# A change to a kernel

A Trainium2 kernel in raw Bass. Each change is traced through the code before it is run; then its result is given, and at the end why.

## The inputs

From the reference program:

~~~python
D_MODEL = 1024
BATCH = 1
SEQ = 256
DEPTH = 1
MOBA_HEADS = 8
MOBA_HEAD_DIM = 64
MOBA_BLOCK = 256
MOBA_TOPK = 3
MOBA_Q_CHUNK = 32
GLA_HEADS = 4
GLA_DK = D_MODEL // 2 // GLA_HEADS
GLA_DV = D_MODEL // GLA_HEADS
GLA_GATE_RANK = 16
GLA_GATE_TAU = 16.0
GLA_CHUNK = 64
T5_BUCKETS = 32
T5_MAX_DIST = 128
D_FF = 4 * D_MODEL
EPS = 1e-6
MOBA_WIDTH = MOBA_HEADS * MOBA_HEAD_DIM
GLA_K_WIDTH = GLA_HEADS * GLA_DK
GLA_V_WIDTH = GLA_HEADS * GLA_DV
IN_SPLIT_SIZES = (MOBA_WIDTH, MOBA_WIDTH, MOBA_WIDTH,
                  GLA_K_WIDTH, GLA_K_WIDTH, GLA_V_WIDTH, GLA_GATE_RANK, GLA_V_WIDTH,
                  D_MODEL, D_MODEL)
IN_SPLIT_POINTS = tuple(sum(IN_SPLIT_SIZES[:i + 1]) for i in range(len(IN_SPLIT_SIZES) - 1))
D_IN = sum(IN_SPLIT_SIZES)
DEPTH_2 = 2
N_EVEN = (DEPTH_2 + 1) // 2
N_ODD = DEPTH_2 // 2
RMS_EPS = 1e-6
LN_EPS = 1e-5
W_A = D_MODEL
CONV_K = 31
A_GROUPS = 8
H_B = 4
DQK_B = D_MODEL // (2 * H_B)
DV_B = D_MODEL // H_B
W_B = H_B * DV_B
def setup_inputs(seed=0):
    out = dict(first_inputs(seed))
    for name, value in second_inputs(seed + 1).items():
        if name != "x":
            out[name + "_2"] = value
    return out
def setup_inputs(seed=0):
    import zlib
    import numpy as np
    out = dict(_drawn_inputs(seed))
    spreads = {}
    factors = {'moba_q_norm_g': 5.94,
     'moba_k_norm_g': 7.471,
     'even_conv_b_2': 3.439,
     'even_gn_b_2': 6.295,
     'even_hn_g_2': 2.911,
     'odd_g_q_2': 8.0,
     'odd_g_kv_2': 4.124}
    for name, (base, spread) in spreads.items():
        noise = np.random.default_rng([zlib.crc32(name.encode()), seed]).standard_normal(out[name].shape)
        drawn = base * np.exp(spread * noise) if base else spread * noise
        out[name] = jnp.asarray(drawn.astype(out[name].dtype))
    for name, factor in factors.items():
        out[name] = (out[name] * factor).astype(out[name].dtype)
    return out
~~~

## The kernel

This version passes the check below. Parts that the changes do not touch are left out, as marked.

~~~python
import math
from contextlib import ExitStack
import concourse.bass as bass
from concourse import mybir
F32 = mybir.dt.float32
F32R = mybir.dt.float32r
I32 = mybir.dt.int32
ALU = mybir.AluOpType
ACT = mybir.ActivationFunctionType
AX = mybir.AxisListType
P = 128
TOK = 256
NT = TOK // P
# ... lines 14 to 16 left out
UNIT = 1024
RAW, SPLIT = 4, 5
# ... lines 19 to 23 left out
VEC_ROWS = {}
VEC_LOADS = [("gbias", "gla_gate_bias"), ("gout", "gla_out_norm_g"), ("norm2", "norm2_g"),
# ... lines 26 to 28 left out
    at = 0
    for name, n in named:
        VEC_ROWS[name] = (at, n)
# ... lines 32 to 35 left out
def program(nc, A, out):
    ctx = ExitStack()
    with ctx:
# ... lines 39 to 41 left out
        def sem(name):
            if name not in sems:
                sems[name] = ctx.enter_context(nc.semaphore(name))
            return sems[name]
        w_in, e_in, o_in = A["w_in"][0], A["even_w_in_2"][0], A["odd_w_in_2"][0]
        CH, UN, CI = [], [], {}
        def chunk(name, w, n0, nn, kts, acts, part=None):
# ... lines 49 to 53 left out
            units = []
            k = ks[0]
            while k <= ks[-1]:
                nk = 1 if len(UN) < 8 else min(per, ks[-1] + 1 - k)
# ... lines 58 to 62 left out
        def chunk_heads(name, w, h0, kts, acts, per):
            CI[name] = len(CH)
            units = [len(UN) + i for i in range(4 // per)]
# ... lines 66 to 68 left out
        for name, n0 in [("mq", 0), ("mk", 512), ("mv", 1024)]:
            chunk(name, w_in, n0, 512, 8, "n1")
        chunk("glow", w_in, 3328, 272, 8, "n1")
        for name, n0 in [("gq", 1536), ("gk", 2048), ("gv0", 2560), ("gv1", 3072),
                         ("go0", 3600), ("go1", 4112), ("gm0", 4624), ("gm1", 5136),
                         ("gg0", 5648), ("gg1", 6160)]:
# ... lines 75 to 78 left out
        for part in (range(0, 4), range(4, 8)):
# ... lines 80 to 144 left out
        whi = [sb(f"whi{i}", [P, UNIT], F32R) for i in range(SPLIT)]
        wlo = [sb(f"wlo{i}", [P, UNIT], F32R) for i in range(SPLIT)]
# ... lines 147 to 149 left out
        a_both = sb("a_both", [P, 2, 8, TOK], F32R)
        a_hi, a_lo = a_both[:, 0], a_both[:, 1]
# ... lines 152 to 154 left out
        vec_in, vec = sb("vec_in", [P, P]), sb("vec", [P, P])
# ... lines 156 to 169 left out
        GXH, GXL = [sb(f"GX{i}", [P, 4, P], F32R, c=c1b) for i in range(2)]
# ... lines 171 to 174 left out
        QKT = sb("QKT", [P, 2, 4, TOK], c=c1)
# ... lines 176 to 180 left out
        GAH, GAL = [sb(f"GA{i}", [P, NT, 4, P], F32R, c=c1t) for i in range(2)]
# ... lines 182 to 211 left out
        PTQ = PT[:, :].rearrange("p (q b) k -> p q b k", b=3)
# ... lines 213 to 221 left out
        if STAGES >= 2:
# ... lines 223 to 261 left out
            DWL = sb("DWL", [P, 4, 2, 384], F32R, c=c3l)
# ... lines 263 to 345 left out
        def aux_done(e, key):
            if key[0] == "u":
                e.wait_ge(sem("u_lo"), key[1] + 1)
                return
            i = PLACE[key]
            e.wait_ge(sem(f"aux_free{i % 4}"), i // 4 + 1)
        def acc_wait(e, c, t):
            if t == 0:
                e.wait_ge(sem("tile0_done"), CI[c] + 1)
            else:
                e.wait_ge(sem("units_used"), CH[CI[c]]["units"][-1] + 1)
        def acc_of(c, t):
            return acc[2 * (CI[c] % 2) + t][:, 0:CH[CI[c]]["nn"]]
        def acc_free(ins, c):
            ins.then_inc(sem(f"acc_free{CI[c] % 2}"), 1)
        def acc_done(e, c, t):
            e.wait_ge(sem(f"acc_free{CI[c] % 2}"), 2 * (CI[c] // 2) + t + 1)
        def joined_bank(e, n, m):
            if m < 2:
                acc_wait(e, f"up{n}", m)
                return acc[2 * (CI[f"up{n}"] % 2) + m]
            aux_wait(e, ("up", n, m - 2))
# ... lines 368 to 375 left out
        def lo_wait(e, u):
            if u in BY_POOL:
                e.wait_ge(sem("lo_done_pool"), BY_POOL.index(u) + 1)
            else:
                e.wait_ge(sem("lo_done"), u + 1 - sum(v < u for v in BY_POOL))
# ... lines 381 to 388 left out
        def w_view(buf, u):
            _, _, nk, _, nn = UN[u]
            return buf[:, 0:nk * nn]
        WHERE = {"n1": (a_hi, a_lo, 0), "mix": (a_hi, a_lo, 0), "n2": (a_hi, a_lo, 0), "en": (a_hi, a_lo, 0),
# ... lines 393 to 395 left out
        def act_tile(name, k):
            if name == "ey":
                name, k = ("ea", k) if k < 8 else ("eh", k - 8)
            if name == "oy":
                name, k = ("yc", k) if k < 8 else ("yd", k - 8)
            key = ("tr", name, k // 2)
            if name == "u":
                key = ("u", k // 2)
                return (b_hi[:, k], b_lo[:, k], key) if k < 12 else (u_hi[:, k - 12], u_lo[:, k - 12], key)
            if name == "eh":
                if k < 4:
                    return b_hi[:, 8 + k], b_lo[:, 8 + k], key
                return e_hi[:, k - 4], e_lo[:, k - 4], key
            if name == "on":
                key = ("on", k // 2)
            if name == "n1" and k < 2:
                key = ("n1a", k)
            hi, lo, o = WHERE[name]
            return hi[:, o + k], lo[:, o + k], key
# ... lines 415 to 417 left out
        OUT_PARTS = ((slice(0, 512), slice(512, 1024)), (slice(0, 512), slice(512, 832), slice(832, 1024)))
        block = ctx.enter_context(nc.Block())
        @block.sync
        def _(sp):
            def load_input(n):
                cs = (slice(0, P), slice(P, 2 * P), slice(2 * P, 512), slice(512, 1024))[n]
                sp.dma_start(H[:, :, cs], A["x"][0].rearrange("(t p) d -> p t d", p=P)[:, :, cs]
                             ).then_inc(sem(f"x_in{n}"), 16)
            load_input(0)
            for u, (w, k, nk, n0, nn) in enumerate(UN):
                if u in X_BEFORE:
                    load_input(X_BEFORE.index(u) + 1)
                if u >= 8:
                    lo_wait(sp, u - RAW if u >= 8 + RAW else u - 8)
                dst = raw[slot(u)][:, 0:nk * nn]
                if len(w.shape) == 2:
                    dst = dst.rearrange("p (k n) -> p k n", k=nk)
                    src = w[k * P:(k + nk) * P, n0:n0 + nn].rearrange("(k p) n -> p k n", p=P)
                else:
                    d = w.shape[2]
                    dst = dst.rearrange("p (k h d) -> p k h d", k=nk, d=d)
                    for i in range(nk - 1):
                        sp.dma_start(dst[:, i], w[(k + i) * P:(k + i + 1) * P, n0 // d:(n0 + nn) // d]
                                     ).then_inc(sem(f"raw_in{slot(u)}"), 16)
                    dst, src = dst[:, nk - 1], w[(k + nk - 1) * P:(k + nk) * P, n0 // d:(n0 + nn) // d]
                sp.dma_start(dst, src).then_inc(sem(f"raw_in{slot(u)}"), 16)
            for i, (t, cs) in enumerate([(0, cs) for cs in OUT_PARTS[0]] + [(1, cs) for cs in OUT_PARTS[1]]):
# ... lines 445 to 449 left out
        def _(pool):
            chain = Chain(pool, "pool_chain")
            pool.memset(n1g_in[:, :], 0.0).then_inc(sem("n1g_zero"), 1)
            pool.memset(vec_in[:, :], 0.0).then_inc(sem("vec_zero"), 1)
# ... lines 454 to 456 left out
            pool.wait_ge(sem("vec_zero"), 1)
            chain(pool.memset(t5x[:, :], NEG))
            pool.wait_ge(sem("x_in2"), 16)
            pool.dma_start(t5x[0:32, :], A["t5_bias"]).then_inc(sem("t5_in"), 16)
            pool.dma_start(onehot, A["onehot"]).then_inc(sem("t5_in"), 16)
            for a in range(2):
                cs = slice(256 * a, 256 * a + 256)
                pool.dma_start(gup[32 * a:32 * a + 16, cs], A["gla_gate_up"][0][:, cs]).then_inc(sem("gup_in"), 16)
            for name, key in VEC_LOADS[0::2]:
                r, n = VEC_ROWS[name]
                pool.dma_start(vec_in[r:r + n, :], A[key][0].rearrange("(r c) -> r c", c=P)).then_inc(sem("vec_in_pool"), 16)
            pool.wait_ge(sem("t5_in"), 32)
            pool.tensor_copy(ONEHOT, onehot).then_inc(sem("onehot"), 1)
            aux_done(pool, ("bias",))
            pool.dma_start(A["skew"][:, 0], bias_rows).then_inc(sem("bias_out"), 16)
            pool.wait_ge(sem("bias_out"), 16)
            for a in range(2):
                src = bass.AP(tensor=A["skew"].tensor, offset=A["skew"].offset + 512 * P * a,
                              ap=[[1, P], [1024 * P, 4], [1, TOK]])
                pool.dma_start(B1[:, 4 * a:4 * a + 4], src).then_inc(sem("bias_in"), 16)
            for t in range(NT):
                aux_done(pool, ("ga", t))
                pool.affine_select(out=GA[:, t], in_=GA[:, t], compare_op=ALU.is_ge, fill=0.0, base=0,
                                   pattern=[[0, 4], [1, P]], channel_multiplier=-1).then_inc(sem("ga_masked"), 1)
            if STAGES >= 2:
                pool.wait_ge(sem("units_used"), CH[CI["dn0"]]["units"][0] + 1)
                chain(pool.memset(FT[:, :, :], 0.0))
                chain(pool.memset(FI[:, :, :], 0.0))
                rows = A["dft_s"].rearrange("n (a c) -> n a c", a=2)
                pool.memset(TAPS, 0.0)
                chain(pool.memset(FW, 0.0))
                for g in range(3):
                    pool.dma_start(SOB[TAP_ROWS[g], 0, :], A["even_conv_w_2"][0]).then_inc(sem("wcv_in"), 16)
                    pool.dma_start(SOB[TAP_ROWS[g], 1, 0:256].rearrange("p (a c) -> p a c", a=2), rows[0:31, :, 0:P]
                                   ).then_inc(sem("wcv_in"), 16)
                for j, (p0, r0, n) in enumerate(F_ROWS):
                    pool.dma_start(FT[p0:p0 + n, j].rearrange("p (a c) -> p a c", a=2), rows[r0:r0 + n, :, 0:P]).then_inc(sem("ft_in"), 16)
                odd = A["dft_s"].rearrange("(f two) (a c) -> f two a c", two=2, a=2)
                for j, (p0, m0, n) in enumerate(I_COLS):
# ... lines 496 to 498 left out
                pool.dma_start(gbias[:, :], A["even_b_gate_2"][0].partition_broadcast(P)).then_inc(sem("gbias_in"), 16)
                pool.dma_start(cvb[:, :], A["even_conv_b_2"][0].partition_broadcast(P)).then_inc(sem("cvb_in"), 16)
                for n in range(2):
                    aux_done(pool, ("ws", n))
                    cs = slice(512 * n, 512 * n + 512)
                    pool.dma_start(WS[64:128, 0, cs], WS[0:64, 0, cs]).then_inc(sem("ws_in"), 16)
                    pool.dma_start(WS[0:64, 1, cs], SOB[64:128, 0, cs]).then_inc(sem("ws_in"), 16)
                pool.wait_ge(sem("units_used"), CH[CI["dn1"]]["units"][-1] + 1)
                pool.dma_start(gng[:, :], A["even_gn_g_2"][0].partition_broadcast(P)).then_inc(sem("gn_in"), 16)
                pool.dma_start(gnb[:, :], A["even_gn_b_2"][0].partition_broadcast(P)).then_inc(sem("gn_in"), 16)
                def swap_halves(n):
                    for b in BLOCK_ORDER:
                        aux_done(pool, ("fx", n, b))
                        for a in range(2):
                            own, other = slice(64 * a, 64 * a + 64), slice(64 - 64 * a, 128 - 64 * a)
# ... lines 514 to 516 left out
                pool.dma_start(A["skew"][0, 0:4], flat(RM)).then_inc(sem("rm_out"), 16)
                pool.wait_ge(sem("rm_out"), 16)
                rows = bass.AP(tensor=A["skew"].tensor, offset=A["skew"].offset, ap=[[0, P], [512, 4], [1, 512]])
                pool.dma_start(MB.rearrange("p h d t -> p h (d t)"), rows).then_inc(sem("mb_in"), 16)
# ... lines 521 to 529 left out
                pool.dma_start(post_g, A["even_g_post_2"][0].partition_broadcast(P)).then_inc(sem("post_in"), 16)
            if STAGES >= 3:
                pool.wait_ge(sem("h_out"), 4)
                pool.dma_start(pos_i[:, :], A["positions_2"][0].rearrange("(t p) -> p t", p=P),
                               allow_slow_non_contiguous=True).then_inc(sem("pos_in"), 16)
                pool.dma_start(invf[:, :], A["inv_freq"].partition_broadcast(P)).then_inc(sem("pos_in"), 16)
                pool.dma_start(dft_s[:, :], A["dft_s"].rearrange("(t p) n -> p t n", p=P)).then_inc(sem("dft_in"), 16)
                pool.dma_start(dft_c[:, :], A["dft_c"].rearrange("a p n -> p a n")).then_inc(sem("dft_in"), 16)
                pool.dma_start(post2[:, :], A["odd_g_post_2"][0].partition_broadcast(P)).then_inc(sem("post_in"), 16)
        @block.scalar
        def _(act):
# ... lines 541 to 547 left out
            def pump(c, ahead=SPLIT - 1):
                last = min(CH[CI[c]]["units"][-1] + ahead, len(UN) - 1)
                while at[0] <= last:
                    u = at[0]
                    act.wait_ge(sem(f"raw_in{slot(u)}"), 16 * loads_by(u))
                    if u >= SPLIT:
                        act.wait_ge(sem("units_used"), u - SPLIT + 1)
                    act.activation(w_view(whi[u % SPLIT], u), w_view(raw[slot(u)], u), ACT.Copy
                                   ).then_inc(sem("hi_done"), 1)
                    at[0] += 1
            def split_hi(name, ks, g=None):
                for j in range(ks[0] // 2, (ks[-1] + 2) // 2):
                    key = ("tr", name, j)
                    aux_wait(act, key)
                    for i in range(min(2, ks[-1] + 1 - 2 * j)):
                        hi = act_tile(name, 2 * j + i)[0]
                        if g is None:
                            ins = act.activation(hi, halves(key)[:, i], ACT.Copy)
                        else:
                            ins = act.activation(hi, halves(key)[:, i], ACT.Copy, scale=g(2 * j + i))
                    ins.then_inc(sem("hi_split"), 1)
            def rstd(ap, n, eps=0):
                use("natural_log_exp_and_others")
                chain(act.activation(ap, ap, ACT.Ln, scale=1.0 / n, bias=epsc[0:ap.shape[0], eps:eps + 1]))
                return act.activation(ap, ap, ACT.Exp, scale=-0.5)
            def norm_stats(i, before):
                for t in range(NT):
                    before(t)
                    chain(act.activation(junk[:, :], H[:, t], ACT.Square, accum_out=stat[:, 2 * i + t:2 * i + t + 1]))
                rstd(stat[:, 2 * i:2 * i + 2], D).then_inc(sem("rstd"), 1)
                act.wait_ge(sem("rstd"), i + 1)
            def rms(i, t):
                return stat[:, 2 * i + t:2 * i + t + 1]
            TABLES = {ACT.Sigmoid: "sigmoid_and_others", ACT.Silu: "silu_and_others"}
            def copy_out(c, dst, t, func=ACT.Copy, scale=1.0):
                if func in TABLES:
                    use(TABLES[func])
                acc_wait(act, c, t)
                acc_free(act.activation(dst, acc_of(c, t), func, scale=scale), c)
# ... lines 587 to 592 stand in the diff
            for k in range(2):
                aux_wait(act, ("n1a", k))
                act.activation(a_hi[:, k], bank(("n1a", k))[:, 0:TOK], ACT.Copy, scale=n1g[:, k:k + 1]
                               ).then_inc(sem("first_hi"), 1)
            pump("mq", -6)
            pump("mq", -5)
            split_hi("n1", range(2, 4), lambda k: n1g[:, k:k + 1])
            pump("mq", -4)
            split_hi("n1", range(4, 6), lambda k: n1g[:, k:k + 1])
# ... lines 602 to 615 stand in the diff
            for w, c in enumerate(("mq", "mk")):
                pump(c)
                for t in range(NT):
                    acc_wait(act, c, t)
                    act.activation(QKN[:, w, t], acc_of(c, t), ACT.Square, scale=rms(0, t)).then_inc(sem("q_square"), 1)
                act.wait_ge(sem("q_sum"), 2 * w + 2)
                rstd(flat(qst[:, w]), 64).then_inc(sem("q_rstd"), 1)
            pump("mv")
            for t in range(NT):
                copy_out("mv", MV[:, t], t, scale=rms(0, t))
            pump("glow")
            act.wait_ge(sem("gl_zero"), 1)
            for t in range(NT):
                acc_wait(act, "glow", t)
                act.activation(GV[:, t, 768:1024], acc_of("glow", t)[:, 0:256], ACT.Copy, scale=rms(0, t))
                acc_free(act.activation(gl[:, t].rearrange("p (a r) -> p a r", a=2)[:, :, 0:16],
                                        acc_of("glow", t)[:, 256:272].unsqueeze(1).to_broadcast([P, 2, 16]),
                                        ACT.Copy, scale=rms(0, t)), "glow")
# ... lines 634 to 638 left out
            for t, PX in enumerate((P0, P1)):
# ... lines 640 to 649 left out
            aux_done(act, ("vec",))
# ... lines 651 to 666 left out
            def probabilities_out(n0, n1):
                for i in range(n0, n1):
                    q0 = TURNED_Q[i]
                    if i < 2:
                        dst, src = PTQ[:, q0:q0 + 4, 0, ::-1], bank(("pt", i))[:, :].rearrange("p (q k) -> p q k", q=4)
                    else:
                        dst, src = PTQ[:, q0:q0 + 2, 1:3, ::-1], bank(("pt", i))[:, :].rearrange("p (q b k) -> p q b k", q=2, b=2)
                    aux_wait(act, ("pt", i))
                    aux_free(act.activation(dst, src, ACT.Copy), ("pt", i))
# ... lines 676 to 702 left out
            for t in range(NT):
                for i in range(2):
# ... lines 705 to 707 left out
                    aux_done(act, ("o", t, i))
# ... lines 709 to 714 left out
            for w, c in enumerate(("gm", "gg")):
# ... lines 716 to 735 left out
            for n in range(9):
                if n < 8:
                    pump(f"up{n}")
                    for b in range(2 if n == 0 else 0):
                        copy_out("up0", RL[:, 0, b], b, ACT.Relu)
                    for m in (2, 3, 0, 1) if n else ():
                        if n > 1 and m == 2:
                            acc_done(act, f"up{n - 1}", 1)
                            aux_done(act, ("up", n - 1, 0))
                            aux_done(act, ("up", n - 1, 1))
# ... lines 746 to 750 left out
            pump("dn0")
            if STAGES >= 2:
# ... lines 753 to 756 left out
                for n in range(2):
                    key, cs = ("ws", n), slice(512 * n, 512 * n + 512)
# ... lines 759 to 763 left out
            if STAGES >= 2:
                def squares(c, i, n, t):
                    acc_wait(act, f"{c}{n}", t)
                    act.activation(junk[:, 512 * t:512 * t + 512], acc_of(f"{c}{n}", t), ACT.Square,
# ... lines 768 to 791 left out
                for t in range(NT):
                    acc_wait(act, "eg", t)
                    act.activation(EZB[:, t], acc_of("eg", t)[:, 0:256], ACT.Copy, scale=rms(2, t)
# ... lines 795 to 804 left out
                def middle_rows(n):
                    cs = slice(512 * n, 512 * n + 512)
# ... lines 807 to 942 left out
            if STAGES >= 3:
                def tile_hi(t, js):
                    ts = slice(P * t, P * t + P)
# ... lines 946 to 985 left out
                for t in range(NT):
                    acc_wait(act, "of", t)
                    act.activation(FXH[:, t], acc_of("of", t), ACT.Copy, scale=rms(3, t)).then_inc(sem("fx_hi"), 1)
# ... lines 989 to 1080 left out
        def _(dve):
            chain = Chain(dve, "dve_chain")
            at = [0]
            def pump(c, ahead=SPLIT - 1, between=None):
                last = min(CH[CI[c]]["units"][-1] + ahead, len(UN) - 1)
# ... lines 1086 to 1092 left out
            def split_lo(name, ks, g=None):
                for j in range(ks[0] // 2, (ks[-1] + 2) // 2):
# ... lines 1095 to 1097 left out
                    for i in range(min(2, ks[-1] + 1 - 2 * j)):
                        hi, lo, _ = act_tile(name, 2 * j + i)
# ... lines 1100 to 1159 left out
            for w in range(2):
                for j in range(2):
                    key = ("qkT", w, j)
                    aux_wait(dve, key)
                    dst = QKT[:, w, 2 * j:2 * j + 2].rearrange("p k (t q) -> p (k t) q", t=2)
                    src = bank(key)[:, :].rearrange("p (k q) -> p k q", k=4)
                    aux_free(dve.tensor_scalar(dst[:, :, ::-1] if w == 0 else dst, src, gain(("mq", "mk")[w], 0),
                                               (0.125, 1.0)[w], ALU.mult, ALU.mult), key)
# ... lines 1168 to 1290 left out
            for n in range(9):
# ... lines 1292 to 1310 left out
                if n >= 1:
                    for j in (2 * n - 2, 2 * n - 1):
                        dve.wait_ge(sem("u_hi"), j + 1)
                        hi, lo = u_pair(j)
# ... lines 1315 to 1568 left out
            if STAGES >= 3:
                def tile_lo(t, js):
                    ts = slice(P * t, P * t + P)
                    for j in js:
# ... lines 1573 to 1575 left out
                        for i in range(2):
                            k = 2 * j + i
                            ins = dve.scalar_tensor_tensor(out=a_lo[:, k, ts], in0=bank(key)[:, P * i:P * i + P],
                                                           scalar=gain("opre", k), in1=a_hi[:, k, ts].bitcast(F32),
# ... lines 1580 to 1610 left out
                def rotate(dst, src, t, n):
# ... lines 1612 to 1619 left out
                    dve.tensor_tensor(dst[:, :, 0:32], a, b, ALU.subtract)
                    chain(dve.tensor_tensor(dst[:, :, 32:64], c, d, ALU.add))
# ... lines 1622 to 1630 left out
                for t in range(NT):
                    dve.wait_ge(sem("fx_hi"), t + 1)
                    acc_free(dve.scalar_tensor_tensor(out=FXL[:, t], in0=acc_of("of", t), scalar=rms(3, t),
                                                      in1=FXH[:, t].bitcast(F32), op0=ALU.mult, op1=ALU.subtract), "of")
                for i, (c0, f0, n) in enumerate(WAVES):
# ... lines 1636 to 1638 left out
                def values(n):
                    pump(f"ov{n}", 3 - n)
                    for t in range(NT):
                        acc_wait(dve, f"ov{n}", t)
                        acc_free(dve.tensor_copy(OV[:, t, 4 * n:4 * n + 4].rearrange("p h d -> p (h d)"),
                                                 acc_of(f"ov{n}", t)), f"ov{n}")
# ... lines 1645 to 1652 left out
                for j in range(2):
                    gs = slice(2 * j, 2 * j + 2)
# ... lines 1655 to 1658 left out
                for j in range(2):
                    key = ("tr", "fr", j)
                    dve.wait_ge(sem("hi_split"), SPLITS[key] + 1)
                    for k in (2 * j, 2 * j + 1):
                        hi, lo, _ = act_tile("fr", k)
                        ins = dve.tensor_tensor(lo, FR[:, k], hi.bitcast(F32), ALU.subtract)
                    aux_free(ins, key)
                def heads_lo(c, i, hi, lo, h0, scale):
                    for b in range(2):
                        hs = slice(h0 + 2 * b, h0 + 2 * b + 2)
                        dve.wait_ge(sem("heads_hi"), 2 * i + b + 1)
                        acc_free(dve.scalar_tensor_tensor(out=lo[:, hs], in0=acc_of(c, b).rearrange("p (h t) -> p h t", h=2),
                                                          scalar=scale, in1=hi[:, hs].bitcast(F32),
# ... lines 1672 to 1693 left out
                for t in range(NT):
                    acc_done(dve, "ozd", t)
                    acc_wait(dve, "ofd", t)
                    acc_free(dve.tensor_tensor(YD[:, t], YD[:, t], acc_of("ofd", t), ALU.mult), "ofd")
# ... lines 1698 to 1710 left out
                for h in range(8):
                    aux_wait(dve, ("os", h))
                    dve.tensor_reduce(omx[:, h], halves(("os", h)), AX.X, ALU.max, negate=True).then_inc(sem("o_max"), 1)
                    if h >= 1:
                        aux_done(dve, ("os", h - 1))
# ... lines 1716 to 1718 left out
                aux_done(dve, ("os", 7))
# ... lines 1720 to 1729 left out
                for t in range(NT):
                    dve.wait_ge(sem("y_squared"), 7 + t)
                    acc_free(dve.tensor_tensor(YTMP2[:, t, 512:1024], acc_of("oy1", t), post2[:, 512:1024], ALU.mult), "oy1")
# ... lines 1733 to 1739 left out
        def _(pe):
            done = [0]
            def product(c, n0=0, n1=None, tiles=range(NT)):
                i, ch = CI[c], CH[CI[c]]
                if i >= 2 and n0 == 0:
                    pe.wait_ge(sem(f"acc_free{i % 2}"), 2 * (i // 2))
                seen = None
                for u in ch["units"][n0:n1]:
                    if tiles[-1] == 1:
                        assert u == done[0]
                        done[0] += 1
                    _, k0, nk, _, nn = UN[u]
                    lo_wait(pe, u)
                    hi = w_view(whi[u % SPLIT], u).rearrange("p (k n) -> p k n", k=nk)
                    lo = w_view(wlo[u % SPLIT], u).rearrange("p (k n) -> p k n", k=nk)
                    for t in tiles:
                        for k in range(nk):
                            ah, al, key = act_tile(ch["acts"], k0 + k)
                            if key[0] == "on":
                                key = ("on", t, key[1])
                            if (t == 0 or key[0] == "on") and key != seen:
                                aux_done(pe, key)
                                seen = key
                            ts = slice(t * P, t * P + P)
                            first = u == ch["units"][0] and k == 0
                            last = u == ch["units"][-1] and k == nk - 1
                            pe.matmul(acc_of(c, t), ah[:, ts], hi[:, k], start=first, stop=False)
                            pe.matmul(acc_of(c, t), ah[:, ts], lo[:, k], start=False, stop=False)
                            ins = pe.matmul(acc_of(c, t), al[:, ts], hi[:, k], start=False, stop=last)
                        if t == 0 and u == ch["units"][-1]:
# ... lines 1770 to 1775 stand in the diff
                for k in range(ch["kts"]):
                    aux_done(pe, act_tile(ch["acts"], k)[2])
                for j, u in enumerate(ch["units"]):
                    assert u == done[0]
                    done[0] += 1
                    _, _, nk, _, nn = UN[u]
                    lo_wait(pe, u)
                    hi = w_view(whi[u % SPLIT], u).rearrange("p (k n) -> p k n", k=nk)
                    lo = w_view(wlo[u % SPLIT], u).rearrange("p (k n) -> p k n", k=nk)
                    for m in range(nn // P):
                        h, cs = nn // P * j + m, slice(P * m, P * m + P)
                        o = acc[2 * (i % 2) + h // 2][:, TOK * (h % 2):TOK * (h % 2) + TOK]
                        for k in range(nk):
                            ah, al, _ = act_tile(ch["acts"], k)
                            ins = pe.matmul(o, hi[:, k, cs], ah, start=k == 0, stop=False)
                            if h == 2 and k == 0:
                                ins.then_inc(sem("tile0_done"), 1)
                            pe.matmul(o, hi[:, k, cs], al, start=False, stop=False)
                            ins = pe.matmul(o, lo[:, k, cs], ah, start=False, stop=k == nk - 1)
                    ins.then_inc(sem("units_used"), 1)
            def product_turned(c, n0=0, n1=None):
                i, ch = CI[c], CH[CI[c]]
                if n0 == 0:
                    pe.wait_ge(sem(f"acc_free{i % 2}"), 2 * (i // 2))
                for u in ch["units"][n0:n1]:
                    assert u == done[0]
                    done[0] += 1
                    _, k0, nk, _, nn = UN[u]
                    lo_wait(pe, u)
                    hi = w_view(whi[u % SPLIT], u).rearrange("p (k n) -> p k n", k=nk)
                    lo = w_view(wlo[u % SPLIT], u).rearrange("p (k n) -> p k n", k=nk)
                    aux_done(pe, act_tile(ch["acts"], k0)[2])
                    for m in range(4):
                        cs = slice(P * m, P * m + P)
                        o = acc[2 * (i % 2) + m // 2][:, TOK * (m % 2):TOK * (m % 2) + TOK]
                        for k in range(nk):
                            ah, al, _ = act_tile(ch["acts"], k0 + k)
                            pe.matmul(o, hi[:, k, cs], ah, start=k0 + k == 0 and m % 2 == 0, stop=False,
                                      skip_group_check=True)
                            pe.matmul(o, hi[:, k, cs], al, start=False, stop=False, skip_group_check=True)
                            ins = pe.matmul(o, lo[:, k, cs], ah, start=False, stop=k0 + k == 7, skip_group_check=True)
                        if m == 1 and u == ch["units"][-1]:
                            ins.then_inc(sem("tile0_done"), 1)
                    ins.then_inc(sem("units_used"), 1)
            def product_joined(n):
                c = f"up{n}"
                i, ch = CI[c], CH[CI[c]]
                pe.wait_ge(sem(f"acc_free{i % 2}"), 2 * (i // 2))
                dst = [acc[2 * (i % 2)], acc[2 * (i % 2) + 1]] + [take(("up", n, j)) for j in range(2)]
                for u in ch["units"]:
                    assert u == done[0]
                    done[0] += 1
                    _, k0, nk, _, nn = UN[u]
                    lo_wait(pe, u)
                    hi = w_view(whi[u % SPLIT], u).rearrange("p (k n) -> p k n", k=nk)
                    lo = w_view(wlo[u % SPLIT], u).rearrange("p (k n) -> p k n", k=nk)
                    for m in (2, 3, 0, 1):
                        cs = slice(P * m, P * m + P)
                        for k in range(nk):
                            pe.matmul(dst[m][:, :].rearrange("p (a t) -> p a t", a=2), hi[:, k, cs], a_both[:, :, k0 + k],
                                      start=k0 + k == 0, stop=False, skip_group_check=True)
                            ins = pe.matmul(dst[m][:, 0:TOK], lo[:, k, cs], a_hi[:, k0 + k], start=False, stop=k0 + k == 7,
                                            skip_group_check=True)
                        if u == ch["units"][-1] and m == 0:
                            ins.then_inc(sem("tile0_done"), 1)
                        elif u == ch["units"][-1] and m >= 2:
                            give(ins, ("up", n, m - 2))
                    ins.then_inc(sem("units_used"), 1)
            order = [0]
            def take(key):
                assert AUX[order[0]] == key, (AUX[order[0]], key)
                i = order[0]
                order[0] += 1
                if i >= 4:
                    pe.wait_ge(sem(f"aux_free{i % 4}"), i // 4)
                return aux[i % 4]
            def give(ins, key):
                ins.then_inc(sem(f"aux_ready{PLACE[key] % 4}"), 1)
            def idle_turns(b, n):
                for _ in range(n):
                    pe.transpose(b[:, 0:P], ident[:, :], ident[:, :])
            def turn(name, ks, src, first=None):
                for j in range(ks[0] // 2, (ks[-1] + 2) // 2):
                    key = ("tr", name, j)
                    b = take(key)
                    if first and 2 * j == ks[0]:
                        first(b)
                    for i in range(min(2, ks[-1] + 1 - 2 * j)):
                        for t in range(NT):
                            ins = pe.transpose(b[:, TOK * i + P * t:TOK * i + P * t + P], src(2 * j + i, t), ident[:, :])
                    give(ins, key)
# ... lines 1867 to 1869 left out
            for _ in range(3):
# ... lines 1871 to 1875 left out
            give(pe.transpose(b[:, 0:P], n1g_in[:, :], ident[:, :]), ("n1g",))
            idle_turns(acc[3], 1)
            for k in range(2):
# ... lines 1879 to 1882 left out
                give(ins, ("n1a", k))
                idle_turns(acc[3], 2)
            product("mq", 0, 1)
            pe.wait_ge(sem("x_in2"), 16)
            turn("n1", range(2, 4), cols(H))
            product("mq", 1, 2)
            pe.wait_ge(sem("x_in3"), 16)
            turn("n1", range(4, 8), cols(H))
            product("mq", 2, 8)
            pe.wait_ge(sem("vec_in"), 16 * (len(VEC_LOADS[1::2]) + 4))
            pe.wait_ge(sem("vec_in_pool"), 16 * len(VEC_LOADS[0::2]))
            b = take(("vec",))
            give(pe.transpose(b[:, 0:P], vec_in[:, :], ident[:, :]), ("vec",))
            product("mk")
# ... lines 1897 to 1900 left out
            give(pe.matmul(b[0:8, :], t5p[:, 1], ONEHOT, start=False, stop=True), ("bias",))
            product("mv")
            for w, c in enumerate(("mq", "mk")):
                for t in range(NT):
                    acc_done(pe, c, t)
                for j in range(2):
# ... lines 1907 to 1912 left out
                    give(ins, ("qkT", w, j))
# ... lines 1914 to 1920 left out
            give(ins, ("glT",))
            for w in range(2):
                for j in range(2):
                    aux_done(pe, ("qkT", w, j))
            def logits(out_ap, p, hp, t, ns):
                rows = slice(64 * p, 64 * p + 64)
                return pe.matmul(out_ap, QKT[rows, 0, hp, P * t:P * t + P], QKT[rows, 1, hp, 0:ns],
                                 start=True, stop=True)
            dst = [take(("qk0", p)) for p in range(2)]
            for hp in range(4):
                ins = [logits(dst[p][:, P * hp:P * hp + P], p, hp, 0, P) for p in range(2)]
            for p in range(2):
                give(ins[p], ("qk0", p))
            dst = [take(("qk1", p, 0)) for p in range(2)]
            for r in range(2):
                ins = [logits(dst[p][:, TOK * r:TOK * r + TOK], p, r, 1, TOK) for p in range(2)]
            for p in range(2):
                give(ins[p], ("qk1", p, 0))
            for p in range(2):
                b = take(("qk1", p, 1))
                for r in range(2):
                    last = logits(b[:, TOK * r:TOK * r + TOK], p, 2 + r, 1, TOK)
                give(last, ("qk1", p, 1))
            product("gk")
            aux_done(pe, ("glT",))
            pe.wait_ge(sem("gup_in"), 32)
            dst = [take(("gz", j)) for j in range(2)]
            for i in range(2):
                ins = []
                for j in range(2):
                    rows, h = slice(32 * j, 32 * j + 16), 2 * j + i
                    ins.append(pe.matmul(dst[j][:, TOK * i:TOK * i + TOK], gup[rows, P * h:P * h + P], glT[rows, :],
                                         start=True, stop=True))
            for j in range(2):
                give(ins[j], ("gz", j))
            product("gv0")
            def turn_probabilities(n0, n1):
                for i in range(n0, n1):
# ... lines 1959 to 1964 left out
                    give(ins, ("pt", i))
            turn_probabilities(0, 2)
            for w, c in enumerate(("gq", "gk")):
                for t in range(NT):
                    acc_done(pe, c, t)
                for j in range(2):
# ... lines 1971 to 1976 left out
                    give(ins, (c + "T", j))
# ... lines 1978 to 1981 left out
            for j in range(2):
                key = ("tr", "ym", j)
                b = take(key)
                for i in (range(4), range(4, 6))[j]:
                    aux_done(pe, ("pt", i))
                for i in range(2):
                    for s, c0, n in ((0, 0, TOK), (1, P, P)):
                        for p in range(2):
                            hp, c = 2 * j + i, TOK * i + c0
                            blk = PTQ[:, hp + 4 * p, 0:2].rearrange("p b k -> p (b k)") if s == 0 else PTQ[:, hp + 4 * p, 2]
                            ins = pe.matmul(b[64 * p:64 * p + 64, c:c + n], MV[:, s, 128 * hp + 64 * p:128 * hp + 64 * p + 64],
                                            blk, start=s == 0, stop=s == 1, skip_group_check=True)
                give(ins, key)
            for key in (("gqT", 0), ("gqT", 1), ("gkT", 0), ("gkT", 1)):
                aux_done(pe, key)
            for t in range(NT):
# ... lines 1998 to 2001 left out
                give(ins, ("ga", t))
# ... lines 2003 to 2005 left out
            give(ins, ("ga", 2))
# ... lines 2007 to 2009 left out
            aux_done(pe, ("ga", 2))
            for t in range(NT):
                pe.wait_ge(sem("ga_lo"), t + 1)
                for i in range(2):
                    b = take(("o", t, i))
                    for h in (2 * i, 2 * i + 1):
                        for u in range(t + 1):
                            o, vs = b[:, TOK * (h % 2):TOK * (h % 2) + TOK], slice(256 * h, 256 * h + 256)
                            hi, lo = (GAH[:, t, h], GAL[:, t, h]) if u == t else (GXH[:, h], GXL[:, h])
                            pe.matmul(o, hi, GVH[:, u, vs], start=u == 0, stop=False)
                            pe.matmul(o, hi, GVL[:, u, vs], start=False, stop=False)
                            ins = pe.matmul(o, lo, GVH[:, u, vs], start=False, stop=u == t)
                    give(ins, ("o", t, i))
# ... lines 2023 to 2031 left out
            pe.wait_ge(sem("mixed"), 2)
            turn("mix", range(4), cols(MX))
            product("bg1")
            product("wo0", 0, 2)
            pe.wait_ge(sem("mixed"), 4)
            turn("mix", range(4, 8), cols(MX))
            product("wo1", 0, 2)
            product("wo0", 2, 4)
            product("wo1", 2, 3)
            def h_added(c, n):
                for t in range(NT):
                    acc_done(pe, f"{c}{n}", t)
            h_added("wo", 0)
            turn("n2", range(4), cols(H))
            product("wo1", 3, 4)
            product_turned("up0", 0, 1)
            h_added("wo", 1)
            turn("n2", range(4, 8), cols(H))
# ... lines 2050 to 2056 stand in the diff
                for n in range(2):
                    b = take(("ws", n))
                    give(pe.matmul(b[:, :], fw[:, :], taps[:, 512 * n:512 * n + 512], start=True, stop=True), ("ws", n))
                product("dn1", 7, 9)
            product("dn1", 9, 15)
            if STAGES >= 2:
                h_added("dn", 0)
                turn("en", range(4), cols(H))
            product("dn1", 15, 16)
            if STAGES >= 2:
                product("ea0", 0, 1)
                h_added("dn", 1)
                turn("en", range(4, 8), cols(H))
                product("ea0", 1, 4)
                product("eg")
                product("eb0")
                for t in range(NT):
                    acc_done(pe, "eg", t)
                for k in range(2):
# ... lines 2076 to 2079 left out
                    give(ins, ("gat", k))
                product("ea1")
                def transformed(n):
                    for b in BLOCK_ORDER:
                        dst = take(("fx", n, b))
# ... lines 2085 to 2088 left out
                        give(pe.matmul(dst[:, :], FT[:, b, 1::2], block_rows(b, n), start=True, stop=True), ("fx", n, b))
                def convolved(n):
                    pe.wait_ge(sem("filtered"), 3 * n + 3)
                    dst = [take(("cvT", n, t)) for t in range(NT)]
                    for t in range(NT):
                        pe.matmul(dst[t][:, :], FI[:, 3 * t], spectrum(2 * t, 0), start=True, stop=False,
                                  skip_group_check=True)
                    ins = [pe.matmul(dst[t][c:c + 64, :], FI[:, 1 + t, c:c + 64], spectrum(1, 0), start=False, stop=True,
                                     skip_group_check=True) for t, c in ((0, 64), (1, 0))]
                    for t in range(NT):
                        give(ins[t], ("cvT", n, t))
# ... lines 2100 to 2103 left out
                for g, R in enumerate((RG, RF)):
# ... lines 2105 to 2108 left out
                give(ins, ("mcol",))
# ... lines 2110 to 2120 left out
                for h in range(4):
                    b = take(("kq", h))
                    for st in range(NT):
                        o, ss = b[:, TOK * st:TOK * st + TOK], slice(P * st, P * st + P)
# ... lines 2125 to 2127 left out
                    give(ins, ("kq", h))
                product("ev1", 2, 4)
                pe.wait_ge(sem("even_consts"), 1)
                def numerators(h):
# ... lines 2132 to 2134 left out
                    for d in range(2):
                        for t in range(NT):
# ... lines 2137 to 2139 left out
                            for i, (blk, st) in enumerate(src):
                                bs = slice(P * blk, P * blk + P)
                                hi, lo = DWH(h)[:, d, bs], DWL[:, h, d, bs]
                                pe.matmul(b[:, 0:258], hi, EVH[:, st, h], start=i == 0, stop=False, skip_group_check=True)
                                pe.matmul(b[:, 0:256], hi, EVL[:, st, h], start=False, stop=False, skip_group_check=True)
                                ins = pe.matmul(b[:, 0:258], lo, EVH[:, st, h], start=False, stop=i == len(src) - 1,
                                                skip_group_check=True)
                            give(ins, ("num", h, d, t))
# ... lines 2148 to 2166 left out
            if STAGES >= 3:
                def turn_pairs(key, src):
# ... lines 2169 to 2172 left out
                    give(ins, key)
                def turn_tile(t):
                    pe.wait_ge(sem("h_out"), 2 * t + 2)
                    for j in range(4):
# ... lines 2177 to 2180 left out
                        give(ins, ("on", t, j))
# ... lines 2182 to 2200 left out
                give(ins, ("krT",))
# ... lines 2202 to 2205 left out
                for g in range(4):
                    b, gs = take(("dft", g)), slice(P * g, P * g + P)
# ... lines 2208 to 2211 left out
                    give(ins, ("dft", g))
                product("ov0")
                product("ov1")
                for g in range(4):
                    aux_done(pe, ("dft", g))
                for j in range(2):
                    key = ("tr", "fr", j)
                    b = take(key)
                    for i in range(2):
                        for w, (c0, n) in enumerate(((0, 129), (129, 127))):
# ... lines 2222 to 2224 left out
                    give(ins, key)
# ... lines 2226 to 2239 left out
                for key in (("qrT", 0), ("qrT", 1), ("qrT", 2), ("qrT", 3), ("krT",)):
                    aux_done(pe, key)
                def turn_head(h):
                    b = take(("opt", h))
                    aux_done(pe, ("os", h))
# ... lines 2245 to 2259 left out
                for h in range(8):
                    b = take(("os", h))
                    for t in range(NT):
                        o = TOK * t
                        ts = slice(P * t, P * t + P)
# ... lines 2265 to 2311 left out
def kernel(**inputs):
# ... lines 2313 to 2318 left out
    A = {name: nc.dram_tensor("in_" + name, a.shape, mybir.dt.from_np(a.dtype), kind="ExternalInput").ap()
         for name, a in arrays.items()}
    A["skew"] = nc.dram_tensor("skew", (8, P, 512), F32, kind="Internal").ap()
# ... lines 2322 to 2325 left out
~~~

## The check

Each version is built for the chip and then run in the instruction-level simulator with its race detector on. The run must end, and the outputs must be finite and agree with the reference within bounds. A version can fail by a data race, a semaphore race, a deadlock, NaN or inf, wrong values, a read of memory that it has not written, or a refusal by the build. The simulator fills memory that was never written with NaN and refuses most reads of bytes that still belong to an earlier tile.

## Change 1, to the kernel above

~~~diff
--- before.py
+++ after.py
@@ -587,6 +587,14 @@
             act.wait_ge(sem("n1g_zero"), 1)
             act.dma_start(n1g_in[0:8, :], A["norm1_g"][0].rearrange("(r c) -> r c", c=P)).then_inc(sem("n1g_in"), 16)
             use("natural_log_exp_and_others")
+            act.wait_ge(sem("vec_zero"), 1)
+            for name, key in VEC_LOADS[1::2]:
+                r, n = VEC_ROWS[name]
+                act.dma_start(vec_in[r:r + n, :], A[key][0].rearrange("(r c) -> r c", c=P)).then_inc(sem("vec_in"), 16)
+            for name, key in (("mq", "moba_q_norm_g"), ("mk", "moba_k_norm_g")):
+                r = VEC_ROWS[name][0]
+                for i in range(2):
+                    act.dma_start(vec_in[r:r + 1, 64 * i:64 * i + 64], A[key]).then_inc(sem("vec_in"), 16)
             act.wait_ge(sem("consts"), 1)
             aux_done(act, ("n1g",))
             pump("mq", -7)
@@ -602,14 +610,6 @@
             pump("mq", -3)
             split_hi("n1", range(6, 8), lambda k: n1g[:, k:k + 1])
             pump("mq", 0)
-            act.wait_ge(sem("vec_zero"), 1)
-            for name, key in VEC_LOADS[1::2]:
-                r, n = VEC_ROWS[name]
-                act.dma_start(vec_in[r:r + n, :], A[key][0].rearrange("(r c) -> r c", c=P)).then_inc(sem("vec_in"), 16)
-            for name, key in (("mq", "moba_q_norm_g"), ("mk", "moba_k_norm_g")):
-                r = VEC_ROWS[name][0]
-                for i in range(2):
-                    act.dma_start(vec_in[r:r + 1, 64 * i:64 * i + 64], A[key]).then_inc(sem("vec_in"), 16)
             for n in range(3):
                 act.wait_ge(sem(f"x_in{n}"), 16)
             norm_stats(0, lambda t: None)
@@ -1770,6 +1770,35 @@
                             ins.then_inc(sem("tile0_done"), 1)
                         if t == 1:
                             ins.then_inc(sem("units_used"), 1)
+            def product_rows(c, n0=0, n1=None):
+                i, ch = CI[c], CH[CI[c]]
+                if i >= 2 and n0 == 0:
+                    pe.wait_ge(sem(f"acc_free{i % 2}"), 2 * (i // 2))
+                seen = None
+                for u in ch["units"][n0:n1]:
+                    assert u == done[0]
+                    done[0] += 1
+                    _, k0, nk, _, nn = UN[u]
+                    lo_wait(pe, u)
+                    hi = w_view(whi[u % SPLIT], u).rearrange("p (k n) -> p k n", k=nk)
+                    lo = w_view(wlo[u % SPLIT], u).rearrange("p (k n) -> p k n", k=nk)
+                    for swap in range(2):
+                        for k in range(nk):
+                            ah, al, key = act_tile(ch["acts"], k0 + k)
+                            if swap == 0 and key != seen:
+                                aux_done(pe, key)
+                                seen = key
+                            first = u == ch["units"][0] and k == 0 and swap == 0
+                            last = u == ch["units"][-1] and k == nk - 1 and swap == 1
+                            for i_part, (a, w) in enumerate(((ah, hi), (ah, lo), (al, hi))):
+                                for t in range(NT):
+                                    row = 64 * (t ^ swap)
+                                    rows, ts = slice(row, row + 64), slice(t * P, t * P + P)
+                                    ins = pe.matmul(acc_of(c, t), a[rows, ts], w[rows, k], start=first and i_part == 0,
+                                                    stop=last and i_part == 2, skip_group_check=True)
+                                    if last and i_part == 2 and t == 0:
+                                        ins.then_inc(sem("tile0_done"), 1)
+                    ins.then_inc(sem("units_used"), 1)
             def product_heads(c):
                 i, ch = CI[c], CH[CI[c]]
                 pe.wait_ge(sem(f"acc_free{i % 2}"), 2 * (i // 2))
@@ -2050,7 +2079,7 @@
             product_turned("up0", 1, 4)
             for n in range(1, 8):
                 product_joined(n)
-            product("dn0")
+            product_rows("dn0")
             product("dn1", 0, 7)
             if STAGES >= 2:
                 pe.wait_ge(sem("taps_lo"), 2)
~~~

### Trace

1. The diff, in order.
 - Hunk 1 (ACT, start): the wait on `vec_zero`, the odd `VEC_LOADS` DMAs and four gain DMAs into `vec_in` now come before the `consts` wait.
 - Hunk 2 (ACT): the same block is removed from after `pump("mq", 0)`.
 - Hunk 3 (PE): defines `product_rows`, which splits contraction into rows 0..63 and 64..127. It touches `acc_of(c, 0)`, `acc_of(c, 1)`, `tile0_done` and `units_used`.
 - Hunk 4 (PE): `product("dn0")` becomes `product_rows("dn0")`.

2. Hunks 1 and 2: could the earlier wait stop ACT for ever? `vec_zero` comes from `pool.memset(vec_in[:, :], 0.0).then_inc(sem("vec_zero"), 1)`, Pool's second printed instruction, after the `n1g_in` memset. No printed wait precedes it, so ACT gets the value 1 without any ACT result. No cycle arises.

3. Are the bytes and count of `vec_in` unchanged? ACT still waits for the memset before writing. It writes the rows of `VEC_LOADS[1::2]` and two gain rows, each gain row as columns 0..63 and 64..127. Pool writes the rows of `VEC_LOADS[0::2]`. `VEC_ROWS` hands out ranges from a running `at`; its advance is not printed but is unaltered. PE waits for `16 * (len(VEC_LOADS[1::2]) + 4)`, exactly the ACT total, and separately for `vec_in_pool`. Only the full total is awaited, so completion order among those DMAs is irrelevant.

4. What waits went with the removed block? Only `vec_zero`, which moved with it. The three `x_in` waits stay in front of `norm_stats`. DMAs issued earlier by ACT can delay the ACT instructions that now come after them, which costs time and no value.

5. `product_rows` arithmetic. For `dn0` the activations are `u`, k = 0..31. The printed `product("dn1", 15, 16)` as the last slice implies 16 units for `dn1`, consistent with `nk` = 2 under `UNIT` = 1024 and `nn` = 512. The exact `chunk` line for `dn0` is left out, but the loops take `nk` from `UN`.
 First trip, swap 0, k = 0, part 0: t = 0 uses row `64 * (0 ^ 0)` = 0 with `a[0:64, 0:128]` and `w[0:64, 0]`; t = 1 uses row 64 with `a[64:128, 128:256]`. On swap 1, t = 0 takes rows 64..127 and t = 1 rows 0..63. Each token tile gets both halves of K for hi·hi, hi·lo and lo·hi. The sum is the old one in another order.

6. Flags. `first` holds on unit 0, k 0, swap 0, with `i_part == 0`, once for each t. The two tiles use different acc buffers, `acc[2 * (i % 2)]` and the next one; each is a 512-column fp32 destination, a whole 2 KiB bank. Each bank's bits are therefore cleared once, and every later write adds. `last` with part 2 gives the stop on swap 1 for both tiles. Values stay right if the writes land one after another.

7. Operand shape: stationary [64, 128], moving [64, 512], output [128, 512], starting at partition 0 or 64 on both inputs. The Trainium skill's TensorE page allows row positions 0, 32, 64 and 96, and the two operands share theirs. `logits` already issues 64-row matmuls at both positions. That those are float32 while these are F32R leaves a builder detail unprinted, so no refusal can be derived.

8. Semaphores. `tile0_done` rises once, on the t = 0 matmul of the final part; `units_used` rises once per unit, on the t = 1 matmul after it. Those are two different instructions. A middle unit, say 7, increments `units_used` once and leaves `tile0_done` alone. `acc_wait` thresholds `CI[c] + 1` and last unit + 1 are met exactly. `done[0]` advances once per unit, so `product("dn1", 0, 7)` finds the expected number.

9. Input waits. `lo_wait(pe, u)` precedes the unit. On swap 0, `aux_done(pe, ("u", k // 2))` waits for `u_lo`; swap 1 reuses the same k values. For nk = 2 one key covers the unit. Nothing is read sooner than in `product`. The `acc_free` wait stands at the start for `n0 == 0`.

10. Now the banks. Call the matmuls at the swap boundary M1 (rows 0, `acc_of(c, 0)`), M2 (rows 64, `acc_of(c, 1)`), M3 (rows 64, `acc_of(c, 0)`), M4 (rows 0, `acc_of(c, 1)`). M1 and M3 write one bank, all four quadrants, from different row tiles; so do M2 and M4. Is there a wait between them? The loop over `swap` contains none: on swap 1 the `aux_done` branch is skipped, and PE never waits on its own semaphore.

11. Does queue order suffice? The Trainium skill's PSUM page says different row tiles cannot access one bank at the same time, that software must synchronise them, and that a collision raises an error or gives wrong sums. Its TensorE page says matmuls on distinct row groups run concurrently, about 4 ns apart, while starts and ends stay in program order. M3 must follow M2 in the same rows, so its stream begins after M1's is nearly or fully in. M1's drain into the bank may still be under way. Program order of ends does not by itself keep the two write intervals apart.

12. The same pattern recurs at each unit boundary: the last t = 0 write of swap 1 comes from rows 64, and the next unit's first t = 0 write from rows 0. There `lo_wait` and `aux_done` concern other engines' results and may already be satisfied, so they do not order the PE writes. Sixteen units would give 31 such handovers for each bank. Elsewhere the printed kernel keeps each row tile in its own bank: `dst = [take(("qk0", p)) for p in range(2)]` and `("gz", j)` do so.

13. Weighing. The moved DMAs close on `vec_zero` and the full `vec_in` count; arithmetic, flags and counts close. What remains is two row tiles sharing an accumulation bank with only queue order between them. If the checker accepts in-order matmul completion as ordering, the version passes; if it treats row tiles as concurrent, it reports a PSUM bank conflict at the first swap of the first `dn0` unit. The second is somewhat more likely, since no printed semaphore orders those writes.

Verdict before the run: it fails with a data race (chance of passing: 45 in 100).

### Result

The version failed with a data race.

~~~text
PsumBankConflict: PSUM bank conflict (core 0): PE WRITE(acc0) and the earlier PE WRITE(acc0) both use PSUM bank 0, partitions 0-31, and nothing orders them: the earlier instruction is PE instruction #1690 and engine PE is only synchronized with PE instructions through #1615. PSUM collision: two Tensor Engine matmuls from different row tiles (stationary operands at SBUF partitions 0 and 64, tiling mode 64x128) write the same PSUM bank quadrant (partitions 0-127 and 0-127) without ordering. The PE array runs different row tiles of one tiling mode concurrently; on trn2 this is NRT error 1004 (PSUM_COLLISION) at 4 or more fp32 columns per matmul and silently wrong sums at 1-2 columns.
Prior Instruction I-6027 :  PE Matmult out=[dt.float32@acc0_set:[[512, 128], [1, 512]]] in=[dt.float32r@whi4_set+512:[[1024, 64], [1, 512]], dt.float32r@b_lo_set+256:[[3072, 64], [1, 128]]] start_tensor_calc=False stop_tensor_calc=False tile_size=(64, 128) tile_position=(0, 0) 
Current Instruction I-6029 :  PE Matmult out=[dt.float32@acc0_set:[[512, 128], [1, 512]]] in=[dt.float32r@whi4_set+65536:[[1024, 64], [1, 512]], dt.float32r@b_hi_set+196608:[[3072, 64], [1, 128]]] start_tensor_calc=False stop_tensor_calc=False tile_size=(64, 128) tile_position=(64, 0) 
~~~

## Trying a fix

Steps 10 to 12 found this fault. PE instruction #1690 (I-6027, rows 0, last `al`·`hi` part of k 1) and I-6029 (rows 64, k 0) both write `acc0`. Both handovers, at `swap` and between units, need a wait on completed matmuls.

~~~diff
--- before.py
+++ after.py
@@ -1777,4 +1777,6 @@
                 seen = None
                 for u in ch["units"][n0:n1]:
+                    if u > ch["units"][0]:
+                        pe.wait_ge(sem("units_used"), u)
                     assert u == done[0]
                     done[0] += 1
@@ -1784,4 +1786,7 @@
                     lo = w_view(wlo[u % SPLIT], u).rearrange("p (k n) -> p k n", k=nk)
                     for swap in range(2):
+                        if swap == 1:
+                            ins.then_inc(sem(f"rows_{c}"), 1)
+                            pe.wait_ge(sem(f"rows_{c}"), u - ch["units"][0] + 1)
                         for k in range(nk):
                             ah, al, key = act_tile(ch["acts"], k0 + k)
~~~

The last matmul of swap 0 raises `rows_dn0`, which reaches unit offset + 1 before swap 1; `units_used` reaches `u` when unit `u - 1` ends. Matmuls complete in order, so each wait covers both banks. Every awaited increment is already issued, so neither wait can deadlock. One semaphore is added to a total that is not printed in full. A value fault hidden behind the conflict remains possible, but the arithmetic and flags close. Chance of passing: 88 in 100.

The patched version passed the check.

The pass confirms that waits on completed matmuls order both handovers, and the patched version was not run on a chip. The patch cures the fault and keeps the row split and the moved DMAs. At every swap and unit boundary PE now waits until the matmuls into both banks have completed. Reversing the swap order on odd units would keep each bank's row tile the same across the unit boundary and make that wait unnecessary; this was not run. The two waits were not tested separately.

## Why change 1 failed

The deciding rule is in the Trainium skill's PSUM page and in the message: different row tiles may not write one bank × quadrant together, and software must order them. Queue order is not enough. Before the change, `product` used 128-row matmuls, so each bank had a single row tile and queue order sufficed.

A chip can be expected to show the fault too: the page measured error 1004 from 4 columns up, and these matmuls write 512. This kernel itself was not run there.

The trace in hindsight. Steps 10 to 12 decided it and hold. The count of 31 handovers per bank holds for 16 units (16 within units, 15 between), but the unit count was inferred, since the `chunk` line is left out. Step 13 left open whether in-order matmul completion counts as ordering; the message settles that it does not across row tiles, unless a wait stands between them. The build took the 64-row F32R matmuls, closing the doubt in step 7. The DMA move of steps 2 to 4 stays in the patched version, which passed. The message did not reach the unit-boundary handover of step 12; the patched version orders it as well.

To carry over. When a change splits the contraction of a TensorE matmul into row tiles, list for each PSUM bank and 32-partition quadrant the row tile of each successive write. Wherever the row tile changes between matmuls of one tiling mode, across loop and unit boundaries too, require an explicit drain or a semaphore wait that covers the earlier write; a wait on that write or on a matmul issued after it does, since matmuls complete in order.
